# A change to a kernel

A Trainium2 kernel in Tile. Each change is traced through the code before it is run; then its result is given, and at the end why.

## The inputs

From the reference program:

~~~python
D_MODEL = 2048
BATCH = 1
SEQ = 256
DEPTH = 1
D_PLE = 256
D_MIX = D_MODEL
POOL_WIDTH = D_MIX // 2
POOL_GROUPS = 4
POOL_GC = POOL_WIDTH // POOL_GROUPS
POOL_WINDOWS = (2, 4, 8, 16)
ATTN_HEADS = 8
HEAD_DIM = 128
ATTN_WIDTH = ATTN_HEADS * HEAD_DIM
IDX_HEADS = 16
IDX_DIM = 64
TOPK_MAX = 256
N_BUCKETS = 32
MAX_DISTANCE = 128
D_FF = 5632
CONV_WIDTH = 3
Q_BLOCK = 128
EPS = 1e-6
IN_SIZES = (POOL_WIDTH, ATTN_WIDTH, ATTN_WIDTH, ATTN_WIDTH,
            IDX_HEADS * IDX_DIM, IDX_DIM, IDX_HEADS)
D_IN = sum(IN_SIZES)
kernel_name = "hymba_pool_dsa_convffn_ple"
_drawn_inputs = setup_inputs
def setup_inputs(seed: int = 0) -> dict:
    key = jax.random.key(seed)
    ks = jax.random.split(key, 20)
    f32 = jnp.float32
    nrm = lambda k, shape, scale: jax.random.normal(k, shape, f32) * scale
    return {
        "x": nrm(ks[0], (BATCH, SEQ, D_MODEL), 1.0),
        "p": nrm(ks[1], (DEPTH, BATCH, SEQ, D_PLE), 1.0),
        "g_mix": 1.0 + nrm(ks[2], (DEPTH, D_MODEL), 0.02),
        "w_in": nrm(ks[3], (DEPTH, D_MODEL, D_IN), D_MODEL ** -0.5),
        "w_pool": nrm(ks[4], (DEPTH, POOL_GROUPS, POOL_GC, POOL_GC), POOL_GC ** -0.5),
        "pool_scale": 1.0 + nrm(ks[5], (DEPTH, POOL_WIDTH), 0.02),
        "rel_bias": nrm(ks[6], (N_BUCKETS, ATTN_HEADS), 0.5),
        "w_out": nrm(ks[7], (DEPTH, D_MIX, D_MODEL), D_MIX ** -0.5),
        "g_ffn": 1.0 + nrm(ks[8], (DEPTH, D_MODEL), 0.02),
        "w_up": nrm(ks[9], (DEPTH, D_MODEL, 2 * D_FF), D_MODEL ** -0.5),
        "conv_w": 1.0 / CONV_WIDTH + nrm(ks[10], (DEPTH, CONV_WIDTH, 2 * D_FF), 0.2),
        "conv_b": nrm(ks[11], (DEPTH, 2 * D_FF), 0.01),
        "w_down": nrm(ks[12], (DEPTH, D_FF, D_MODEL), D_FF ** -0.5),
        "g_ple": 1.0 + nrm(ks[13], (DEPTH, D_MODEL), 0.02),
        "w_ple_gate": nrm(ks[14], (DEPTH, D_MODEL, D_MODEL), D_MODEL ** -0.5),
        "w_ple_proj": nrm(ks[15], (DEPTH, D_PLE, D_MODEL), D_PLE ** -0.5),
        "g_final": 1.0 + nrm(ks[16], (D_MODEL,), 0.02),
    }
def setup_inputs(seed=0):
    import zlib
    import numpy as np
    out = dict(_drawn_inputs(seed))
    spreads = {}
    factors = {'g_mix': 2.865,
     'pool_scale': 5.534,
     'g_ffn': 8.0,
     'conv_b': 22.703,
     'g_ple': 64.0,
     'g_final': 8.433}
    for name, (base, spread) in spreads.items():
        noise = np.random.default_rng([zlib.crc32(name.encode()), seed]).standard_normal(out[name].shape)
        drawn = base * np.exp(spread * noise) if base else spread * noise
        out[name] = __import__('jax').numpy.asarray(drawn.astype(out[name].dtype))
    for name, factor in factors.items():
        out[name] = (out[name] * factor).astype(out[name].dtype)
    return out
~~~

## The kernel

This version passes the check below.

~~~python
import math
from contextlib import ExitStack
import numpy as np
import concourse.bass as bass
import concourse.tile as tile
from concourse import mybir
from concourse._compat import with_exitstack
F32 = mybir.dt.float32
F32R = mybir.dt.float32r
AF = mybir.ActivationFunctionType
OP = mybir.AluOpType
AX = mybir.AxisListType
PSUM = bass.MemoryType.PSUM
DRAM = bass.MemoryType.DRAM
P = 128
S = 256
D = 2048
KT = D // P
NH = 8
IH = 16
FF = 5632
NF = FF // P
EPS = 1e-6
WINDOWS = (2, 4, 8, 16)
TOPK = 64
NEG = -3.0e38
BIG = 1.0e30
PAD = 16
C_GMIX, C_GFFN, C_GPLE, C_PS, C_CONV = 0, 16, 32, 48, 56
N_PRM = C_CONV + 2 * NF * 4
K_ACC0, K_ACC1, K_PEN0, K_PEN1, K_OH, K_INV = 0, 128, 384, 512, 768, 1152
N_CST = K_INV + 4 * PAD
@with_exitstack
def layer(ctx: ExitStack, tc: tile.TileContext, a: dict):
    nc = tc.nc
    V, A, T, G = nc.vector, nc.scalar, nc.tensor, nc.gpsimd
    cst = ctx.enter_context(tc.tile_pool(name="cst", bufs=1))
    wraw = ctx.enter_context(tc.tile_pool(name="wraw", bufs=4))
    whi = ctx.enter_context(tc.tile_pool(name="whi", bufs=3))
    wlo = ctx.enter_context(tc.tile_pool(name="wlo", bufs=3))
    tmp = ctx.enter_context(tc.tile_pool(name="tmp", bufs=2))
    dram = ctx.enter_context(tc.tile_pool(name="dram", bufs=1, space=DRAM))
    acc = ctx.enter_context(tc.tile_pool(name="acc", bufs=4, space=PSUM))
    aux = ctx.enter_context(tc.tile_pool(name="aux", bufs=4, space=PSUM))
    def unit(src, n=1024, keep=None):
        raw = wraw.tile([P, 1024], F32, name="raw")
        nc.sync.dma_start(raw[:, :n], src)
        hi = (keep or whi).tile([P, 1024], F32R, name="hi", bufs=8 if keep else None)
        A.copy(hi[:, :n], raw[:, :n])
        lo = (keep or wlo).tile([P, 1024], F32R, name="lo", bufs=8 if keep else None)
        V.tensor_sub(lo[:, :n], raw[:, :n], hi[:, :n].bitcast(F32))
        return hi, lo
    prm = cst.tile([P, N_PRM], F32, name="prm")
    nc.scalar.dma_start(prm, a["prm"])
    ident = cst.tile([P, P], F32, name="ident")
    nc.scalar.dma_start(ident, a["ident"])
    x = cst.tile([P, 2, D], F32, name="x")
    hT = cst.tile([P, KT, 2 * S], F32R, name="hT")
    rbc = cst.tile([P, S], F32, name="rbc")
    mhalf = cst.tile([P, 2], F32, name="mhalf")
    G.memset(mhalf, -0.5)
    NU = 4
    ub = cst.tile([P, NU, S + 2], F32, name="ub")
    G.memset(ub[:, :, 0:2], 0.0)
    def split(dst_hi, dst_lo, src, scale=None):
        if scale is None:
            A.copy(dst_hi, src)
            V.tensor_sub(dst_lo, src, dst_hi.bitcast(F32))
        else:
            A.activation(dst_hi, src, AF.Copy, scale=scale)
            V.scalar_tensor_tensor(dst_lo, src, scale, dst_hi.bitcast(F32),
                                   op0=OP.mult, op1=OP.subtract)
    def rstd_col(ssq, name):
        n = ssq.shape[1]
        ms = tmp.tile([P, n], F32, name="ms")
        V.tensor_scalar(ms, ssq, 1.0 / D, EPS, op0=OP.mult, op1=OP.add)
        return rstd_of(ms, name)
    def rstd_of(ms, name):
        n = ms.shape[1]
        r0 = tmp.tile([P, n], F32, name="r0")
        G.tensor_tensor(r0, ms, mhalf[:, :n], op=OP.pow)
        r1 = tmp.tile([P, n], F32, name="r1")
        V.tensor_mul(r1, r0, r0)
        V.scalar_tensor_tensor(r1, r1, -0.5, ms, op0=OP.mult, op1=OP.mult)
        r = cst.tile([P, n], F32, name=name)
        V.scalar_tensor_tensor(r, r1, 1.5, r0, op0=OP.add, op1=OP.mult)
        return r
    def rstd_rows(r):
        ps = aux.tile([P, 512], F32, name="ps")
        for t in range(2):
            T.matmul(ps[:, t * P:(t + 1) * P], r[:, t:t + 1].to_broadcast([P, P]), ident,
                     start=True, stop=True)
        V.tensor_copy(rbc, ps[:, :S])
    def cm_matmul(ps, hi, lo, act, kts, m, first, last, w0=0):
        for i, kt in enumerate(kts):
            w = slice(w0 + i * m, w0 + (i + 1) * m)
            T.matmul(ps[:m, :], hi[:, w], act[:, kt, :],
                     start=first and i == 0, stop=False)
            T.matmul(ps[:m, :S], lo[:, w], act[:, kt, :S],
                     start=False, stop=last and i == len(kts) - 1)
    def cm_tile(src, c, m=P):
        ps = acc.tile([P, 512], F32, name="pa")
        n = 8 * m
        for h in range(2):
            hi, lo = unit(src[c][:, h * n:(h + 1) * n], n)
            cm_matmul(ps, hi, lo, hT, range(8 * h, 8 * h + 8), m, h == 0, h == 1)
        return ps
    def cm_evict(dst, ps, p0=0, p1=P, rows=None):
        b = tmp.tile([P, S], F32, name="eb", bufs=3)
        A.copy(b[p0:p1], ps[p0:p1, S:])
        V.tensor_add(b[p0:p1], ps[p0:p1, :S], b[p0:p1])
        V.tensor_mul(dst, b[p0:p1], rbc[p0:p1])
    def tm_matmul(pss, hi, lo, act, kts, first, last, toks=(0, 1), n=512, w0=0):
        for i, kt in enumerate(kts):
            w = slice(w0 + i * n, w0 + (i + 1) * n)
            for t in toks:
                xh = act[:, kt, t * P:(t + 1) * P]
                xl = act[:, kt, S + t * P:S + (t + 1) * P]
                T.matmul(pss[t][:, :n], xh, hi[:, w], start=first and i == 0, stop=False)
                T.matmul(pss[t][:, :n], xh, lo[:, w], start=False, stop=False)
                T.matmul(pss[t][:, :n], xl, hi[:, w], start=False,
                         stop=last and i == len(kts) - 1)
    def to_hT(n, gcol):
        for kp in range(2):
            ps = aux.tile([P, 512], F32, name="ps")
            for j in range(2):
                kt = 4 * n + 2 * kp + j
                for t in range(2):
                    T.transpose(ps[:, j * S + t * P:j * S + (t + 1) * P],
                                x[:, t, kt * P:(kt + 1) * P], ident)
            for j in range(2):
                kt = 4 * n + 2 * kp + j
                split(hT[:, kt, :S], hT[:, kt, S:], ps[:, j * S:(j + 1) * S],
                      prm[:, gcol + kt:gcol + kt + 1])
    def add_residual(n, pss, ssq):
        for t in range(2):
            xs = x[:, t, n * 512:(n + 1) * 512]
            V.tensor_add(xs, pss[t], xs)
            sq = tmp.tile([P, 512], F32, name="sq")
            A.activation(sq, xs, AF.Square, accum_out=ssq[:, t, n:n + 1])
    def sum4(ssq):
        s = tmp.tile([P, 2], F32, name="s4")
        V.tensor_reduce(s, ssq, axis=AX.X, op=OP.add)
        return s
    ssq_f = cst.tile([P, 2, 4], F32, name="ssq_f")
    ssq_p = cst.tile([P, 2, 4], F32, name="ssq_p")
    with ExitStack() as c1:
        ar = c1.enter_context(tc.tile_pool(name="ar", bufs=1))
        catP = ar.tile([P, 8, 2 * S], F32R, name="catP")
        xr = [ar.tile([P, 8, S], F32, name="xr0", tag="tb"),
              ar.tile([P, 8, S], F32, name="xr1", tag="L1")]
        cc = ar.tile([P, N_CST], F32, name="cc")
        rb = ar.tile([32, NH], F32, name="rb")
        ssq0 = tmp.tile([P, 2, 4], F32, name="ssq0")
        ps_kw = aux.tile([P, 512], F32, name="ps")
        ps_qi = [acc.tile([P, 512], F32, name="pa") for _ in range(4)]
        for kt in range(KT):
            if kt < 2 or kt % 2 == 0:
                k1 = kt + 1 if kt < 2 else kt + 2
                nc.sync.dma_start(xr[kt // 8][:, kt % 8:(k1 - 1) % 8 + 1, :],
                                  a["xT"][:, kt:k1, :])
            hi, lo = unit(a["w_first"][kt], 592)
            split(hT[:, kt, :S], hT[:, kt, S:], xr[kt // 8][:, kt % 8, :],
                  prm[:, C_GMIX + kt:C_GMIX + kt + 1])
            cm_matmul(ps_kw, hi, lo, hT, (kt,), 80, kt == 0, kt == KT - 1, 512)
            for j in range(4):
                cm_matmul(ps_qi[j], hi, lo, hT, (kt,), P, kt == 0, kt == KT - 1, j * P)
            if kt in (6, 7):
                nc.sync.dma_start(x[:, kt - 6, :], a["x"][kt - 6])
            if kt >= 12:
                for t in range(2):
                    c = kt - 12
                    sq = tmp.tile([P, 512], F32, name="sq")
                    A.activation(sq, x[:, t, c * 512:(c + 1) * 512], AF.Square,
                                 accum_out=ssq0[:, t, c:c + 1])
        nc.scalar.dma_start(cc, a["cst"])
        nc.scalar.dma_start(rb, a["rel_bias"])
        r_mix = rstd_col(sum4(ssq0), "r_mix")
        rstd_rows(r_mix)
        kx = ar.tile([P, S], F32, name="kx")
        cm_evict(kx[0:64], ps_kw, 0, 64)
        nc.scalar.dma_start(kx[64:128], kx[0:64])
        wxT = ar.tile([P, S], F32, name="wxT")
        cm_evict(wxT[64:80], ps_kw, 64, 80)
        wx = ar.tile([P, 2, IH], F32, name="wx")
        def head_weights():
            psw = aux.tile([P, 512], F32, name="ps")
            for t in range(2):
                T.transpose(psw[:, t * IH:(t + 1) * IH], wxT[64:80, t * P:(t + 1) * P],
                            ident[64:80, 64:80])
            V.tensor_copy(wx, psw[:, :2 * IH])
        s0 = [cc[:, K_ACC0:K_ACC0 + P], cc[:, K_ACC1:K_ACC1 + S]]
        sc = [ar.tile([P, P], F32, name="sc0"), ar.tile([P, S], F32, name="sc1")]
        def query(ps):
            qx = ar.tile([P, S], F32, name="qx", bufs=5)
            cm_evict(qx, ps)
            return qx
        def score(j, qx):
            pds = [aux.tile([P, 512], F32, name="ps") for _ in range(2)]
            for e in range(2):
                q0 = slice(64 * e, 64 * e + 64)
                T.matmul(pds[e][:, :P], qx[q0, :P], kx[q0, :P], start=True, stop=True)
                T.matmul(pds[e][:, P:P + S], qx[q0, P:], kx[q0, :], start=True, stop=True)
            for e in range(2):
                h = 2 * j + e
                rl = ar.tile([P, 384], F32, name="rl", bufs=2)
                A.activation(rl, pds[e][:, :384], AF.Relu, scale=1.0 / 32.0)
                for t in range(2):
                    src = s0[t] if h == 0 else sc[t]
                    V.scalar_tensor_tensor(sc[t], rl[:, :P] if t == 0 else rl[:, P:],
                                           wx[:, t, h:h + 1], src, op0=OP.mult, op1=OP.add)
        qxs = [query(ps) for ps in ps_qi]
        qk = ar.tile([P, 2 * NH, S], F32, name="qk", tag="qkA")
        def qk_tile(j):
            cm_evict(qk[:, j, :], cm_tile(a["w_qk"], j))
        for j in range(4, IH // 2):
            ps = cm_tile(a["w_qi"], j - 4)
            qxs.append(query(ps))
            if j == 4:
                head_weights()
            score(j - 4, qxs[j - 4])
        for j in range(4):
            qk_tile(j)
            score(j + 4, qxs[j + 4])
        one = ar.tile([P, S], F32, name="one")
        G.memset(one, 1.0)
        m8, wk, cur = [], [], list(sc)
        for t in range(2):
            m8.append(ar.tile([P, 8], F32, name=f"m8{t}"))
            wk.append(ar.tile([P, P * (t + 1)], F32, name=f"wk{t}"))
        def topk_round(r, t):
            V.max(out=m8[t], in_=cur[t])
            if r < TOPK // 8 - 1:
                V.match_replace(out=wk[t], in_to_replace=m8[t], in_values=cur[t], imm_value=NEG)
                cur[t] = wk[t]
        def penalty(t):
            n = P * (t + 1)
            thr = m8[t][:, 7:8]
            gt = ar.tile([P, n], F32, name=f"gt{t}")
            cnt = ar.tile([P, 1], F32, name=f"cnt{t}")
            V.tensor_scalar(gt, sc[t], thr, None, op0=OP.is_gt, op1=OP.add, accum_out=cnt)
            need = ar.tile([P, 1], F32, name=f"need{t}")
            V.tensor_scalar(need, cnt, -1.0, float(TOPK), op0=OP.mult, op1=OP.add)
            eq = ar.tile([P, n], F32, name=f"eq{t}")
            V.tensor_scalar(eq, sc[t], thr, None, op0=OP.is_equal)
            V.tensor_tensor_scan(wk[t], one[:, :n], eq, 0.0, op0=OP.mult, op1=OP.add)
            V.scalar_tensor_tensor(eq, wk[t], need, eq, op0=OP.is_le, op1=OP.mult)
            V.tensor_add(gt, gt, eq)
            pn = ar.tile([P, n], F32, name=f"pen{t}")
            k0 = K_PEN0 if t == 0 else K_PEN1
            V.scalar_tensor_tensor(pn, gt, BIG, cc[:, k0:k0 + n], op0=OP.mult, op1=OP.add)
            return pn
        for r in range(TOPK // 8):
            qk_tile(4 + r)
            for t in range(2):
                topk_round(r, t)
        pen = []
        for t in range(2):
            qk_tile(12 + t)
            pen.append(penalty(t))
        for j in range(14, 16):
            qk_tile(j)
        psb = aux.tile([P, 512], F32, name="ps")
        T.matmul(psb[:NH, :384], rb, cc[:32, K_OH:K_OH + 384], start=True, stop=True)
        bv = ar.tile([NH, 384], F32, name="bv")
        V.tensor_copy(bv, psb[:NH, :384])
        bd = dram.tile([NH, P, 384], F32, name="bd")
        nc.scalar.dma_start(bd, bv[:, None, :].to_broadcast([NH, P, 384]))
        tb = ar.tile([P, NH, S], F32, name="tb", tag="tb")
        nc.scalar.dma_start(tb, bass.AP(tensor=bd.tensor, offset=bd.offset + 127,
                                        ap=[[383, P], [P * 384, NH], [1, S]]))
        L = [ar.tile([P, NH, P], F32, name="L0"), ar.tile([P, NH, S], F32, name="L1", tag="L1")]
        nm, sm = [], []
        for t in range(2):
            nm.append(ar.tile([P, NH], F32, name=f"nm{t}"))
            sm.append(ar.tile([P, NH], F32, name=f"sm{t}"))
        def logits(t):
            n = P * (t + 1)
            hb = 512 // n
            for h0 in range(0, NH, hb):
                pl = aux.tile([P, 512], F32, name="ps")
                for h in range(h0, h0 + hb):
                    T.matmul(pl[:, (h - h0) * n:(h - h0 + 1) * n],
                             qk[:, h, t * P:(t + 1) * P], qk[:, NH + h, :n],
                             start=True, stop=True)
                hs = slice(h0, h0 + hb)
                V.scalar_tensor_tensor(L[t][:, hs, :],
                                       pl.rearrange("p (h s) -> p h s", s=n), P ** -0.5,
                                       tb[:, hs, S - n:], op0=OP.mult, op1=OP.add)
        def softmax(t, hs):
            n = P * (t + 1)
            Lh = L[t][:, hs, :]
            V.tensor_add(Lh, Lh, pen[t][:, None, :].to_broadcast([P, hs.stop - hs.start, n]))
            V.tensor_reduce(nm[t][:, hs], Lh, axis=AX.X, op=OP.max, negate=True)
            for h in range(hs.start, hs.stop):
                A.activation(L[t][:, h, :], L[t][:, h, :], AF.Exp, bias=nm[t][:, h:h + 1],
                             accum_out=sm[t][:, h:h + 1])
            V.reciprocal(sm[t][:, hs], sm[t][:, hs])
            for h in range(hs.start, hs.stop):
                V.tensor_scalar(L[t][:, h, :], L[t][:, h, :], sm[t][:, h:h + 1], None,
                                op0=OP.mult)
        v = ar.tile([P, 2, NH * P], F32, name="v")
        for n in range(2):
            pss = [acc.tile([P, 512], F32, name="pa") for _ in range(2)]
            for g in range(8):
                hi, lo = unit(a["w_v"][n][:, g * 1024:(g + 1) * 1024])
                tm_matmul(pss, hi, lo, hT, (2 * g, 2 * g + 1), g == 0, g == 7)
                if n == 0 and g < 2:
                    logits(g)
                elif n == 0 and g >= 4:
                    softmax(0, slice(2 * (g - 4), 2 * (g - 4) + 2))
                elif n == 1 and g % 2 == 0:
                    softmax(1, slice(g, g + 2))
            for t in range(2):
                A.activation(v[:, t, n * 512:(n + 1) * 512], pss[t], AF.Copy,
                             scale=r_mix[:, t:t + 1])
        catA = ar.tile([P, NH, 2 * S], F32R, name="catA", tag="qkA")
        def transposed(h):
            pt = ar.tile([P, 2, 384], F32, name="pt", bufs=2)
            for e in range(2):
                pp = aux.tile([P, 512], F32, name="ps")
                T.transpose(pp[:, :P], L[0][:, h + e, :], ident)
                T.transpose(pp[:, P:S], L[1][:, h + e, :P], ident)
                T.transpose(pp[:, S:384], L[1][:, h + e, P:], ident)
                A.copy(pt[:, e, :], pp[:, :384])
            return pt
        def attend(h, pt):
            po = aux.tile([P, 512], F32, name="ps")
            for e in range(2):
                vs = slice((h + e) * P, (h + e + 1) * P)
                T.matmul(po[:, e * S:(e + 1) * S], v[:, 0, vs], pt[:, e, :S],
                         start=e == 0, stop=False, skip_group_check=True)
                T.matmul(po[:, e * S + P:(e + 1) * S], v[:, 1, vs], pt[:, e, S:],
                         start=False, stop=e == 1, skip_group_check=True)
            po2 = po.rearrange("p (e s) -> p e s", s=S)
            split(catA[:, h:h + 2, :S], catA[:, h:h + 2, S:], po2)
        pw = ar.tile([P, 4, 2, 2 * P], F32, name="pw", tag="tb")
        nc.scalar.dma_start(pw, a["w_pool"])
        def pooled(g, u):
            cur, w = u, 1
            while w < WINDOWS[g]:
                nx = ar.tile([P, 2, PAD + S], F32, name="pn", bufs=2)
                if 2 * w < WINDOWS[g]:
                    G.memset(nx[:, :, :PAD], 0.0)
                V.tensor_add(nx[:, :, PAD:], cur[:, :, PAD:], cur[:, :, PAD - w:PAD + S - w])
                cur, w = nx, 2 * w
            pl = ar.tile([P, 2, S], F32, name="pl", bufs=2)
            inv = cc[:, K_INV + g * PAD:K_INV + (g + 1) * PAD]
            V.tensor_mul(cur[:, :, PAD:2 * PAD], cur[:, :, PAD:2 * PAD],
                         inv[:, None, :].to_broadcast([P, 2, PAD]))
            V.scalar_tensor_tensor(pl, cur[:, :, PAD:], 1.0 / WINDOWS[g], u[:, :, PAD:],
                                   op0=OP.mult, op1=OP.subtract)
            return pl
        def pool_map(g, pl):
            po = aux.tile([P, 512], F32, name="ps")
            for d in range(2):
                for c in range(2):
                    T.matmul(po[:, d * S:(d + 1) * S], pw[:, g, c, d * P:(d + 1) * P],
                             pl[:, c, :], start=c == 0, stop=c == 1)
            for d in range(2):
                kt = 2 * g + d
                split(catP[:, kt, :S], catP[:, kt, S:], po[:, d * S:(d + 1) * S],
                      prm[:, C_PS + kt:C_PS + kt + 1])
        done = []
        for i, g in enumerate((3, 2, 1, 0)):
            u = ar.tile([P, 2, PAD + S], F32, name="pu", bufs=2)
            G.memset(u[:, :, :PAD], 0.0)
            for j in range(2):
                cm_evict(u[:, j, PAD:], cm_tile(a["w_u"], 2 * g + j))
                if j == 0:
                    pt = transposed(2 * i)
                else:
                    attend(2 * i, pt)
                    if done:
                        pool_map(*done.pop())
            done.append((g, pooled(g, u)))
        def out_units(n, pss, gs, first, last):
            for i, g in enumerate(gs):
                hi, lo = unit(a["w_out"][n][:, g * 1024:(g + 1) * 1024])
                act, k0 = (catP, 2 * g) if g < 4 else (catA, 2 * g - 8)
                tm_matmul(pss, hi, lo, act, (k0, k0 + 1), first and i == 0,
                          last and i == len(gs) - 1)
        def out_done(n, pss):
            add_residual(n, pss, ssq_f)
            to_hT(n, C_GFFN)
        for n in range(4):
            pss = [acc.tile([P, 512], F32, name="pa") for _ in range(2)]
            out_units(n, pss, (4, 5, 6), True, False)
            if n == 0:
                pool_map(*done.pop())
            out_units(n, pss, (7, 3, 2, 1, 0), False, True)
            out_done(n, pss)
    pin = ctx.enter_context(tc.tile_pool(name="pin", bufs=1))
    pr = pin.tile([P, 2, S], F32, name="pr")
    nc.scalar.dma_start(pr, a["pT"])
    pT = pin.tile([P, 2, 2 * S], F32R, name="pT")
    split(pT[:, :, :S], pT[:, :, S:], pr)
    with ExitStack() as c2:
        far = c2.enter_context(tc.tile_pool(name="far", bufs=1))
        aT = far.tile([P, NF, 2 * S], F32R, name="aT")
        r_ffn = rstd_col(sum4(ssq_f), "r_ffn")
        rstd_rows(r_ffn)
        nu = 0
        def conv(ps, c):
            nonlocal nu
            u = ub[:, nu % NU, :]
            nu += 1
            cm_evict(u[:, 2:], ps)
            k = C_CONV + 4 * c
            t = far.tile([P, S], F32, name="cv", bufs=4)
            A.activation(t, u[:, 2:], AF.Identity, bias=prm[:, k + 3:k + 4],
                         scale=prm[:, k + 2:k + 3])
            V.scalar_tensor_tensor(t, u[:, 1:S + 1], prm[:, k + 1:k + 2], t,
                                   op0=OP.mult, op1=OP.add)
            V.scalar_tensor_tensor(t, u[:, :S], prm[:, k:k + 1], t, op0=OP.mult, op1=OP.add)
            return t
        def up_pair(c, ps2):
            ts = [conv(ps2[e], 2 * c + e) for e in range(2)]
            A.activation(ts[0], ts[0], AF.Silu)
            V.tensor_mul(ts[0], ts[0], ts[1])
            split(aT[:, c, :S], aT[:, c, S:], ts[0])
        ps2 = [acc.tile([P, 512], F32, name="pa") for _ in range(2)]
        for h in range(2):
            for e in range(2):
                hi, lo = unit(a["w_up"][e][:, h * 1024:(h + 1) * 1024])
                cm_matmul(ps2[e], hi, lo, hT, range(8 * h, 8 * h + 8), P, h == 0, h == 1)
        up_pair(0, ps2)
        for c in range(1, NF):
            up_pair(c, [cm_tile(a["w_up"], 2 * c + e) for e in range(2)])
        for n in range(4):
            pss = [acc.tile([P, 512], F32, name="pa") for _ in range(2)]
            for g in range(NF // 2):
                hi, lo = unit(a["w_down"][n][:, g * 1024:(g + 1) * 1024])
                tm_matmul(pss, hi, lo, aT, (2 * g, 2 * g + 1), g == 0, g == NF // 2 - 1)
            add_residual(n, pss, ssq_p)
            to_hT(n, C_GPLE)
    with ExitStack() as c3:
        gar = c3.enter_context(tc.tile_pool(name="gar", bufs=1))
        pps = {}
        def project(n):
            pps[n] = [aux.tile([P, 512], F32, name="ps") for _ in range(2)]
            hi, lo = unit(a["w_pp"][n])
            tm_matmul(pps[n], hi, lo, pT, (0, 1), True, True)
        project(0)
        gf = gar.tile([P, D], F32, name="gf")
        nc.scalar.dma_start(gf, bass.AP(tensor=a["g_final"].tensor, offset=a["g_final"].offset,
                                        ap=[[0, P], [1, D]]))
        r_ple = rstd_col(sum4(ssq_p), "r_ple")
        gx = gar.tile([P, 2, D], F32, name="gx")
        ssq_o = gar.tile([P, 2, 5], F32, name="ssq_o")
        seen = gar.tile([P, 2], F32, name="seen")
        def finish(t, c0, n, pp, pg, slot):
            xs = x[:, t, c0:c0 + n]
            sg = gar.tile([P, 512], F32, name="sg", bufs=3)
            A.activation(sg[:, :n], pg, AF.Sigmoid, scale=r_ple[:, t:t + 1])
            V.tensor_mul(sg[:, :n], pp, sg[:, :n])
            V.tensor_add(xs, xs, sg[:, :n])
            sq = tmp.tile([P, 512], F32, name="sq")
            A.activation(sq[:, :n], xs, AF.Square, accum_out=ssq_o[:, t, slot:slot + 1])
            V.tensor_mul(gx[:, t, c0:c0 + n], xs, gf[:, c0:c0 + n])
        def store(t, slots):
            ms = gar.tile([P, 1], F32, name=f"ms{t}")
            V.tensor_scalar(ms, ssq_o[:, t, slots - 1:slots], seen[:, t:t + 1], 1.0 / D,
                            op0=OP.add, op1=OP.mult)
            r = rstd_of(ms, f"r_o{t}")
            for h in range(4):
                sl = gx[:, t, h * 512:(h + 1) * 512]
                if h % 2 == 0:
                    V.tensor_scalar(sl, sl, r, None, op0=OP.mult)
                else:
                    A.activation(sl, sl, AF.Copy, scale=r)
                eng = nc.sync if h % 2 == 0 else nc.scalar
                eng.dma_start(a["out"][t * P:(t + 1) * P, h * 512:(h + 1) * 512], sl)
        def sum_seen(t, slots):
            V.tensor_reduce(seen[:, t:t + 1], ssq_o[:, t, :slots - 1], axis=AX.X, op=OP.add)
            V.tensor_scalar(seen[:, t:t + 1], seen[:, t:t + 1], EPS * D, None, op0=OP.add)
        for n in range(3):
            pgs = [acc.tile([P, 512], F32, name="pa") for _ in range(2)]
            for g in range(8):
                hi, lo = unit(a["w_pg"][n][:, g * 1024:(g + 1) * 1024])
                tm_matmul(pgs, hi, lo, hT, (2 * g, 2 * g + 1), g == 0, g == 7)
                if g == 5:
                    project(n + 1)
            for t in range(2):
                finish(t, n * 512, 512, pps[n][t], pgs[t], n)
        sum_seen(0, 4)
        pgs = [acc.tile([P, 512], F32, name="pa") for _ in range(3)]
        ws = []
        for g in range(8):
            ws.append(unit(a["w_pg"][3][:, g * 1024:(g + 1) * 1024], keep=gar))
            tm_matmul(pgs, *ws[g], hT, (2 * g, 2 * g + 1), g == 0, g == 7, toks=(0,))
        finish(0, 1536, 512, pps[3][0], pgs[0], 3)
        store(0, 4)
        for c in range(2):
            for g in range(8):
                for i in range(2):
                    tm_matmul([None, pgs[1 + c][:, :S]], *ws[g], hT, (2 * g + i,), g + i == 0,
                              g + i == 8, toks=(1,), n=S, w0=i * 512 + c * S)
            finish(1, 1536 + c * S, S, pps[3][1][:, c * S:(c + 1) * S], pgs[1 + c][:, :S], 3 + c)
            if c == 0:
                sum_seen(1, 5)
        store(1, 5)
def _cm(w):
    k, c = w.shape
    return np.ascontiguousarray(
        w.reshape(k // P, P, c // P, P).transpose(2, 1, 0, 3).reshape(c // P, P, k))
def _tm(w, n=512):
    k, c = w.shape
    return np.ascontiguousarray(
        w.reshape(k // P, P, c // n, n).transpose(2, 1, 0, 3).reshape(c // n, P, k // P * n))
def _col(g):
    return np.asarray(g).reshape(-1, P).T
def _buckets():
    d = np.arange(S)
    big = 16 + np.floor(np.log(np.maximum(d, 1) / 16.0) / math.log(8.0) * 16 + 1e-9).astype(int)
    return np.where(d < 16, d, np.minimum(big, 31))
def _constants():
    c = np.zeros((P, N_CST), np.float32)
    p = np.arange(P)[:, None]
    s = np.arange(S)[None]
    c[:, K_ACC0:K_ACC0 + P] = np.where(s[:, :P] <= p, 0, NEG)
    c[:, K_ACC1:K_ACC1 + S] = np.where(s <= p + P, 0, NEG)
    c[:, K_PEN0:K_PEN0 + P] = np.where(s[:, :P] <= p, -BIG, -2 * BIG)
    c[:, K_PEN1:K_PEN1 + S] = np.where(s <= p + P, -BIG, -2 * BIG)
    b = _buckets()
    for i in range(384):
        c[b[max(255 - i, 0)], K_OH + i] = 1.0
    for g, w in enumerate(WINDOWS):
        c[:, K_INV + g * PAD:K_INV + (g + 1) * PAD] = (
            w / np.minimum(np.arange(PAD) + 1, w)).astype(np.float32)
    return c
def kernel(**inputs):
    import concourse.bacc as bacc
    from concourse.bass_utils import run_bass_kernel_spmd
    i = {k: np.asarray(v) for k, v in inputs.items()}
    w_in = i["w_in"][0]
    o = np.cumsum([0, 1024, 1024, 1024, 1024, 1024, 64, 16])
    order = np.arange(2 * NF).reshape(2, NF).T.reshape(-1)
    conv = np.concatenate([i["conv_w"][0], i["conv_b"]], 0)
    conv = conv.reshape(4, 2 * NF, P)[:, order].transpose(2, 1, 0).reshape(P, -1)
    arrays = {
        "prm": np.concatenate([_col(i["g_mix"]), _col(i["g_ffn"]), _col(i["g_ple"]),
                               _col(i["pool_scale"]), conv], 1),
        "ident": np.eye(P, dtype=np.float32),
        "cst": _constants(),
        "x": i["x"].reshape(2, P, D),
        "xT": i["x"][0].T.reshape(KT, P, S).transpose(1, 0, 2),
        "w_first": np.concatenate([w_in[:, o[4]:o[4] + 512], w_in[:, o[5]:o[7]]],
                                  1).reshape(KT, P, 592),
        "w_qi": _cm(w_in[:, o[4] + 512:o[5]]),
        "w_qk": _cm(w_in[:, o[1]:o[3]]),
        "w_v": _tm(w_in[:, o[3]:o[4]]),
        "w_u": _cm(w_in[:, :o[1]]),
        "w_pool": i["w_pool"][0].reshape(4, 2, P, 2 * P).transpose(2, 0, 1, 3),
        "rel_bias": i["rel_bias"],
        "w_out": _tm(i["w_out"][0]),
        "w_up": _cm(i["w_up"][0])[order],
        "w_down": _tm(i["w_down"][0]),
        "w_pg": _tm(i["w_ple_gate"][0]),
        "w_pp": _tm(i["w_ple_proj"][0]),
        "pT": i["p"][0, 0].T.reshape(2, P, S).transpose(1, 0, 2),
        "g_final": i["g_final"],
    }
    arrays = {k: np.ascontiguousarray(v) for k, v in arrays.items()}
    nc = bacc.Bacc("TRN2", target_bir_lowering=False, num_devices=1)
    aps = {k: nc.dram_tensor(f"in_{k}", v.shape, mybir.dt.from_np(v.dtype),
                             kind="ExternalInput").ap() for k, v in arrays.items()}
    aps["out"] = nc.dram_tensor("out", (S, D), F32, kind="ExternalOutput").ap()
    with tile.TileContext(nc) as tc:
        layer(tc, aps)
    r = run_bass_kernel_spmd(nc, [{f"in_{k}": v for k, v in arrays.items()}], core_ids=[0])
    return r.results[0]["out"].reshape(1, S, D)
~~~

## The check

Each version is built for the chip and then run in the instruction-level simulator with its race detector on. The run must end, and the outputs must be finite and agree with the reference within bounds. A version can fail by a data race, a semaphore race, a deadlock, NaN or inf, wrong values, a read of memory that it has not written, or a refusal by the build. The simulator fills memory that was never written with NaN and refuses most reads of bytes that still belong to an earlier tile. Tile gives a tile its slot at its first write; tiles of one tag take their slots in the order in which the code first writes them, while other ready work may be reordered; a deadlock over slots is found when the kernel is built. The race detector takes semaphore waits and drains, with what follows from them, as order. Queue order serves between TensorE's matmuls and transposes, except in the row-tile case below; on another engine it does not order a compute instruction's write after an earlier compute instruction's read, whatever the distance. It also counts as data races, when nothing orders them, two engines on one PSUM bank and 32-partition quadrant, reads included; two matmuls from different row tiles of one tiling mode into one bank and quadrant; and two Pool instructions in which different Q7 cores both read or both write the same 16 partitions, the cores being counted from each operand's start partition. A wait on an engine's compute instruction covers its earlier compute instructions. Most reads of SBUF or PSUM bytes last written under another tensor's name are refused, padding included.

## Change 1, to the kernel above

~~~diff
--- before.py
+++ after.py
@@ -26,8 +26,10 @@
 NEG = -3.0e38
 BIG = 1.0e30
 PAD = 16
+WARM = 4
+NVK = (NH * P + 80) // 3
+UNIT = 3 * NVK
 C_GMIX, C_GFFN, C_GPLE, C_PS, C_CONV = 0, 16, 32, 48, 56
-N_PRM = C_CONV + 2 * NF * 4
 K_ACC0, K_ACC1, K_PEN0, K_PEN1, K_OH, K_INV = 0, 128, 384, 512, 768, 1152
 N_CST = K_INV + 4 * PAD
 @with_exitstack
@@ -43,23 +45,27 @@
     acc = ctx.enter_context(tc.tile_pool(name="acc", bufs=4, space=PSUM))
     aux = ctx.enter_context(tc.tile_pool(name="aux", bufs=4, space=PSUM))
     def unit(src, n=1024, keep=None):
-        raw = wraw.tile([P, 1024], F32, name="raw")
+        raw = wraw.tile([P, UNIT], F32, name="raw")
         nc.sync.dma_start(raw[:, :n], src)
-        hi = (keep or whi).tile([P, 1024], F32R, name="hi", bufs=8 if keep else None)
+        hi = (keep or whi).tile([P, 1024 if keep else UNIT], F32R, name="hi", bufs=8 if keep else None)
         A.copy(hi[:, :n], raw[:, :n])
-        lo = (keep or wlo).tile([P, 1024], F32R, name="lo", bufs=8 if keep else None)
+        lo = (keep or wlo).tile([P, 1024 if keep else UNIT], F32R, name="lo", bufs=8 if keep else None)
         V.tensor_sub(lo[:, :n], raw[:, :n], hi[:, :n].bitcast(F32))
         return hi, lo
-    prm = cst.tile([P, N_PRM], F32, name="prm")
-    nc.scalar.dma_start(prm, a["prm"])
+    prm = cst.tile([P, C_CONV + S], F32, name="prm")
+    nc.sync.dma_start(prm, a["prm"])
     ident = cst.tile([P, P], F32, name="ident")
-    nc.scalar.dma_start(ident, a["ident"])
+    cnv = cst.tile([P, 2 * NF * 4], F32, name="cnv")
     x = cst.tile([P, 2, D], F32, name="x")
     hT = cst.tile([P, KT, 2 * S], F32R, name="hT")
     rbc = cst.tile([P, S], F32, name="rbc")
     mhalf = cst.tile([P, 2], F32, name="mhalf")
     G.memset(mhalf, -0.5)
     NU = 4
+    zero = rbc
+    G.memset(zero, 0.0)
+    act0 = tmp.tile([P, 2], F32, name="act0")
+    A.activation(act0, mhalf, AF.Relu)
     ub = cst.tile([P, NU, S + 2], F32, name="ub")
     G.memset(ub[:, :, 0:2], 0.0)
     def split(dst_hi, dst_lo, src, scale=None):
@@ -98,8 +104,9 @@
                      start=first and i == 0, stop=False)
             T.matmul(ps[:m, :S], lo[:, w], act[:, kt, :S],
                      start=False, stop=last and i == len(kts) - 1)
-    def cm_tile(src, c, m=P):
-        ps = acc.tile([P, 512], F32, name="pa")
+    def cm_tile(src, c, m=P, ps=None):
+        if ps is None:
+            ps = acc.tile([P, 512], F32, name="pa")
         n = 8 * m
         for h in range(2):
             hi, lo = unit(src[c][:, h * n:(h + 1) * n], n)
@@ -152,47 +159,68 @@
         cc = ar.tile([P, N_CST], F32, name="cc")
         rb = ar.tile([32, NH], F32, name="rb")
         ssq0 = tmp.tile([P, 2, 4], F32, name="ssq0")
-        ps_kw = aux.tile([P, 512], F32, name="ps")
-        ps_qi = [acc.tile([P, 512], F32, name="pa") for _ in range(4)]
+        def square_x(c):
+            for t in range(2):
+                sq = tmp.tile([P, 512], F32, name="sq")
+                A.activation(sq, x[:, t, c * 512:(c + 1) * 512], AF.Square,
+                             accum_out=ssq0[:, t, c:c + 1])
+        warm = aux.tile([P, 512], F32, name="ps")
+        pvk = [[(aux if n == 2 else acc).tile([P, 512], F32, name="ps" if n == 2 else "pa")
+                for _ in range(2)] for n in range(3)]
+        for _ in range(WARM):
+            T.matmul(warm[:, :S], zero[:, :P], zero, start=True, stop=True)
         for kt in range(KT):
-            if kt < 2 or kt % 2 == 0:
-                k1 = kt + 1 if kt < 2 else kt + 2
+            if kt == 1 or (kt and kt % 2 == 0):
+                k1 = kt + 1 if kt == 1 else kt + 2
                 nc.sync.dma_start(xr[kt // 8][:, kt % 8:(k1 - 1) % 8 + 1, :],
                                   a["xT"][:, kt:k1, :])
-            hi, lo = unit(a["w_first"][kt], 592)
-            split(hT[:, kt, :S], hT[:, kt, S:], xr[kt // 8][:, kt % 8, :],
+            hi, lo = unit(a["w_first"][kt], 3 * NVK)
+            split(hT[:, kt, :S], hT[:, kt, S:],
+                  xr[kt // 8][:, kt % 8, :] if kt else prm[:, C_CONV:],
                   prm[:, C_GMIX + kt:C_GMIX + kt + 1])
-            cm_matmul(ps_kw, hi, lo, hT, (kt,), 80, kt == 0, kt == KT - 1, 512)
-            for j in range(4):
-                cm_matmul(ps_qi[j], hi, lo, hT, (kt,), P, kt == 0, kt == KT - 1, j * P)
-            if kt in (6, 7):
-                nc.sync.dma_start(x[:, kt - 6, :], a["x"][kt - 6])
-            if kt >= 12:
-                for t in range(2):
-                    c = kt - 12
-                    sq = tmp.tile([P, 512], F32, name="sq")
-                    A.activation(sq, x[:, t, c * 512:(c + 1) * 512], AF.Square,
-                                 accum_out=ssq0[:, t, c:c + 1])
-        nc.scalar.dma_start(cc, a["cst"])
-        nc.scalar.dma_start(rb, a["rel_bias"])
+            for n in range(3):
+                tm_matmul(pvk[n], hi, lo, hT, (kt,), kt == 0, kt == KT - 1, n=NVK, w0=n * NVK)
+            if kt == 3:
+                nc.sync.dma_start(ident, a["ident"])
+            if kt in (7, 9, 11, 13):
+                c = (kt - 7) // 2
+                cs = slice(c * 512, (c + 1) * 512)
+                nc.sync.dma_start(x[:, :, cs], a["x"][:, :, cs])
+            if kt in (11, 13, 15):
+                square_x((kt - 11) // 2)
+        square_x(3)
+        nc.sync.dma_start(cc, a["cst"])
+        nc.sync.dma_start(rb, a["rel_bias"])
+        nc.sync.dma_start(cnv, a["conv"])
         r_mix = rstd_col(sum4(ssq0), "r_mix")
         rstd_rows(r_mix)
+        kd = ar.tile([P, 2, 2, 64], F32, name="kd")
+        wx = ar.tile([P, 2, IH], F32, name="wx")
+        v = ar.tile([P, 2, NH * P], F32, name="v")
+        for t in range(2):
+            rt = r_mix[:, t:t + 1]
+            for e in range(2):
+                A.activation(kd[:, t, e, :], pvk[2][t][:, NVK - 80:NVK - 16], AF.Copy, scale=rt)
+            A.activation(wx[:, t, :], pvk[2][t][:, NVK - 16:NVK], AF.Copy, scale=rt)
+        for n in range(3):
+            w = NVK if n < 2 else NVK - 80
+            for t in range(2):
+                vs = v[:, t, n * NVK:n * NVK + w]
+                if t == 0:
+                    A.activation(vs, pvk[n][t][:, :w], AF.Copy, scale=r_mix[:, t:t + 1])
+                else:
+                    V.tensor_scalar(vs, pvk[n][t][:, :w], r_mix[:, t:t + 1], None, op0=OP.mult)
         kx = ar.tile([P, S], F32, name="kx")
-        cm_evict(kx[0:64], ps_kw, 0, 64)
-        nc.scalar.dma_start(kx[64:128], kx[0:64])
-        wxT = ar.tile([P, S], F32, name="wxT")
-        cm_evict(wxT[64:80], ps_kw, 64, 80)
-        wx = ar.tile([P, 2, IH], F32, name="wx")
-        def head_weights():
-            psw = aux.tile([P, 512], F32, name="ps")
+        def index_keys():
+            ps = aux.tile([P, 512], F32, name="ps")
             for t in range(2):
-                T.transpose(psw[:, t * IH:(t + 1) * IH], wxT[64:80, t * P:(t + 1) * P],
-                            ident[64:80, 64:80])
-            V.tensor_copy(wx, psw[:, :2 * IH])
+                T.transpose(ps[:, t * P:(t + 1) * P], kd[:, t, :, :].rearrange("p e d -> p (e d)"),
+                            ident)
+            V.tensor_copy(kx, ps[:, :S])
         s0 = [cc[:, K_ACC0:K_ACC0 + P], cc[:, K_ACC1:K_ACC1 + S]]
         sc = [ar.tile([P, P], F32, name="sc0"), ar.tile([P, S], F32, name="sc1")]
         def query(ps):
-            qx = ar.tile([P, S], F32, name="qx", bufs=5)
+            qx = ar.tile([P, S], F32, name="qx", bufs=3)
             cm_evict(qx, ps)
             return qx
         def score(j, qx):
@@ -209,19 +237,30 @@
                     src = s0[t] if h == 0 else sc[t]
                     V.scalar_tensor_tensor(sc[t], rl[:, :P] if t == 0 else rl[:, P:],
                                            wx[:, t, h:h + 1], src, op0=OP.mult, op1=OP.add)
-        qxs = [query(ps) for ps in ps_qi]
         qk = ar.tile([P, 2 * NH, S], F32, name="qk", tag="qkA")
         def qk_tile(j):
             cm_evict(qk[:, j, :], cm_tile(a["w_qk"], j))
-        for j in range(4, IH // 2):
-            ps = cm_tile(a["w_qi"], j - 4)
+        qxs = []
+        for j in range(IH // 2):
+            ps = aux.tile([P, 512], F32, name="ps") if j == 0 else None
+            ps = cm_tile(a["w_qi"], j, ps=ps)
+            if j == 0:
+                index_keys()
             qxs.append(query(ps))
-            if j == 4:
-                head_weights()
-            score(j - 4, qxs[j - 4])
-        for j in range(4):
+            if j >= 2:
+                score(j - 2, qxs[j - 2])
+        for j in range(2):
             qk_tile(j)
-            score(j + 4, qxs[j + 4])
+            score(j + 6, qxs[j + 6])
+        psb = aux.tile([P, 512], F32, name="ps")
+        T.matmul(psb[:NH, :384], rb, cc[:32, K_OH:K_OH + 384], start=True, stop=True)
+        bv = ar.tile([NH, 384], F32, name="bv")
+        V.tensor_copy(bv, psb[:NH, :384])
+        bd = dram.tile([NH, P, 384], F32, name="bd")
+        nc.scalar.dma_start(bd, bv[:, None, :].to_broadcast([NH, P, 384]))
+        tb = ar.tile([P, NH, S], F32, name="tb", tag="tb")
+        nc.scalar.dma_start(tb, bass.AP(tensor=bd.tensor, offset=bd.offset + 127,
+                                        ap=[[383, P], [P * 384, NH], [1, S]]))
         one = ar.tile([P, S], F32, name="one")
         G.memset(one, 1.0)
         m8, wk, cur = [], [], list(sc)
@@ -236,12 +275,12 @@
         def penalty(t):
             n = P * (t + 1)
             thr = m8[t][:, 7:8]
-            gt = ar.tile([P, n], F32, name=f"gt{t}")
+            gt = ar.tile([P, n], F32, name=f"gt{t}", tag="gt")
             cnt = ar.tile([P, 1], F32, name=f"cnt{t}")
             V.tensor_scalar(gt, sc[t], thr, None, op0=OP.is_gt, op1=OP.add, accum_out=cnt)
             need = ar.tile([P, 1], F32, name=f"need{t}")
             V.tensor_scalar(need, cnt, -1.0, float(TOPK), op0=OP.mult, op1=OP.add)
-            eq = ar.tile([P, n], F32, name=f"eq{t}")
+            eq = ar.tile([P, n], F32, name=f"eq{t}", tag="eq")
             V.tensor_scalar(eq, sc[t], thr, None, op0=OP.is_equal)
             V.tensor_tensor_scan(wk[t], one[:, :n], eq, 0.0, op0=OP.mult, op1=OP.add)
             V.scalar_tensor_tensor(eq, wk[t], need, eq, op0=OP.is_le, op1=OP.mult)
@@ -250,43 +289,22 @@
             k0 = K_PEN0 if t == 0 else K_PEN1
             V.scalar_tensor_tensor(pn, gt, BIG, cc[:, k0:k0 + n], op0=OP.mult, op1=OP.add)
             return pn
-        for r in range(TOPK // 8):
-            qk_tile(4 + r)
-            for t in range(2):
-                topk_round(r, t)
-        pen = []
-        for t in range(2):
-            qk_tile(12 + t)
-            pen.append(penalty(t))
-        for j in range(14, 16):
-            qk_tile(j)
-        psb = aux.tile([P, 512], F32, name="ps")
-        T.matmul(psb[:NH, :384], rb, cc[:32, K_OH:K_OH + 384], start=True, stop=True)
-        bv = ar.tile([NH, 384], F32, name="bv")
-        V.tensor_copy(bv, psb[:NH, :384])
-        bd = dram.tile([NH, P, 384], F32, name="bd")
-        nc.scalar.dma_start(bd, bv[:, None, :].to_broadcast([NH, P, 384]))
-        tb = ar.tile([P, NH, S], F32, name="tb", tag="tb")
-        nc.scalar.dma_start(tb, bass.AP(tensor=bd.tensor, offset=bd.offset + 127,
-                                        ap=[[383, P], [P * 384, NH], [1, S]]))
         L = [ar.tile([P, NH, P], F32, name="L0"), ar.tile([P, NH, S], F32, name="L1", tag="L1")]
         nm, sm = [], []
         for t in range(2):
             nm.append(ar.tile([P, NH], F32, name=f"nm{t}"))
             sm.append(ar.tile([P, NH], F32, name=f"sm{t}"))
-        def logits(t):
+        def logits(t, h0):
             n = P * (t + 1)
             hb = 512 // n
-            for h0 in range(0, NH, hb):
-                pl = aux.tile([P, 512], F32, name="ps")
-                for h in range(h0, h0 + hb):
-                    T.matmul(pl[:, (h - h0) * n:(h - h0 + 1) * n],
-                             qk[:, h, t * P:(t + 1) * P], qk[:, NH + h, :n],
-                             start=True, stop=True)
-                hs = slice(h0, h0 + hb)
-                V.scalar_tensor_tensor(L[t][:, hs, :],
-                                       pl.rearrange("p (h s) -> p h s", s=n), P ** -0.5,
-                                       tb[:, hs, S - n:], op0=OP.mult, op1=OP.add)
+            pl = aux.tile([P, 512], F32, name="ps")
+            for h in range(h0, h0 + hb):
+                T.matmul(pl[:, (h - h0) * n:(h - h0 + 1) * n],
+                         qk[:, 2 * h, t * P:(t + 1) * P], qk[:, 2 * h + 1, :n],
+                         start=True, stop=True)
+            hs = slice(h0, h0 + hb)
+            V.scalar_tensor_tensor(L[t][:, hs, :], pl.rearrange("p (h s) -> p h s", s=n), P ** -0.5,
+                                   tb[:, hs, S - n:], op0=OP.mult, op1=OP.add)
         def softmax(t, hs):
             n = P * (t + 1)
             Lh = L[t][:, hs, :]
@@ -299,21 +317,20 @@
             for h in range(hs.start, hs.stop):
                 V.tensor_scalar(L[t][:, h, :], L[t][:, h, :], sm[t][:, h:h + 1], None,
                                 op0=OP.mult)
-        v = ar.tile([P, 2, NH * P], F32, name="v")
-        for n in range(2):
-            pss = [acc.tile([P, 512], F32, name="pa") for _ in range(2)]
-            for g in range(8):
-                hi, lo = unit(a["w_v"][n][:, g * 1024:(g + 1) * 1024])
-                tm_matmul(pss, hi, lo, hT, (2 * g, 2 * g + 1), g == 0, g == 7)
-                if n == 0 and g < 2:
-                    logits(g)
-                elif n == 0 and g >= 4:
-                    softmax(0, slice(2 * (g - 4), 2 * (g - 4) + 2))
-                elif n == 1 and g % 2 == 0:
-                    softmax(1, slice(g, g + 2))
+        for r in range(TOPK // 8):
+            qk_tile(2 + r)
             for t in range(2):
-                A.activation(v[:, t, n * 512:(n + 1) * 512], pss[t], AF.Copy,
-                             scale=r_mix[:, t:t + 1])
+                topk_round(r, t)
+        pen = []
+        for t in range(2):
+            qk_tile(10 + t)
+            pen.append(penalty(t))
+        for j in range(12, 16):
+            qk_tile(j)
+            if j >= 14:
+                h0 = 4 * (j - 14)
+                logits(0, h0)
+                softmax(0, slice(h0, h0 + 4))
         catA = ar.tile([P, NH, 2 * S], F32R, name="catA", tag="qkA")
         def transposed(h):
             pt = ar.tile([P, 2, 384], F32, name="pt", bufs=2)
@@ -361,19 +378,25 @@
                 kt = 2 * g + d
                 split(catP[:, kt, :S], catP[:, kt, S:], po[:, d * S:(d + 1) * S],
                       prm[:, C_PS + kt:C_PS + kt + 1])
-        done = []
+        done, pts = [], {}
         for i, g in enumerate((3, 2, 1, 0)):
             u = ar.tile([P, 2, PAD + S], F32, name="pu", bufs=2)
             G.memset(u[:, :, :PAD], 0.0)
             for j in range(2):
                 cm_evict(u[:, j, PAD:], cm_tile(a["w_u"], 2 * g + j))
-                if j == 0:
-                    pt = transposed(2 * i)
+                if i < 2:
+                    h0 = 4 * i + 2 * j
+                    logits(1, h0)
+                    softmax(1, slice(h0, h0 + 2))
                 else:
-                    attend(2 * i, pt)
-                    if done:
-                        pool_map(*done.pop())
+                    h0 = 4 * (i - 2) + 2 * j
+                    pts[h0] = transposed(h0)
+                    if h0:
+                        attend(h0 - 2, pts[h0 - 2])
+                if j == 1 and done:
+                    pool_map(*done.pop())
             done.append((g, pooled(g, u)))
+        attend(6, pts[6])
         def out_units(n, pss, gs, first, last):
             for i, g in enumerate(gs):
                 hi, lo = unit(a["w_out"][n][:, g * 1024:(g + 1) * 1024])
@@ -385,10 +408,10 @@
             to_hT(n, C_GFFN)
         for n in range(4):
             pss = [acc.tile([P, 512], F32, name="pa") for _ in range(2)]
-            out_units(n, pss, (4, 5, 6), True, False)
+            out_units(n, pss, (3, 2, 1), True, False)
             if n == 0:
                 pool_map(*done.pop())
-            out_units(n, pss, (7, 3, 2, 1, 0), False, True)
+            out_units(n, pss, (4, 5, 6, 7, 0), False, True)
             out_done(n, pss)
     pin = ctx.enter_context(tc.tile_pool(name="pin", bufs=1))
     pr = pin.tile([P, 2, S], F32, name="pr")
@@ -406,13 +429,13 @@
             u = ub[:, nu % NU, :]
             nu += 1
             cm_evict(u[:, 2:], ps)
-            k = C_CONV + 4 * c
+            k = 4 * c
             t = far.tile([P, S], F32, name="cv", bufs=4)
-            A.activation(t, u[:, 2:], AF.Identity, bias=prm[:, k + 3:k + 4],
-                         scale=prm[:, k + 2:k + 3])
-            V.scalar_tensor_tensor(t, u[:, 1:S + 1], prm[:, k + 1:k + 2], t,
+            A.activation(t, u[:, 2:], AF.Identity, bias=cnv[:, k + 3:k + 4],
+                         scale=cnv[:, k + 2:k + 3])
+            V.scalar_tensor_tensor(t, u[:, 1:S + 1], cnv[:, k + 1:k + 2], t,
                                    op0=OP.mult, op1=OP.add)
-            V.scalar_tensor_tensor(t, u[:, :S], prm[:, k:k + 1], t, op0=OP.mult, op1=OP.add)
+            V.scalar_tensor_tensor(t, u[:, :S], cnv[:, k:k + 1], t, op0=OP.mult, op1=OP.add)
             return t
         def up_pair(c, ps2):
             ts = [conv(ps2[e], 2 * c + e) for e in range(2)]
@@ -540,16 +563,16 @@
     conv = conv.reshape(4, 2 * NF, P)[:, order].transpose(2, 1, 0).reshape(P, -1)
     arrays = {
         "prm": np.concatenate([_col(i["g_mix"]), _col(i["g_ffn"]), _col(i["g_ple"]),
-                               _col(i["pool_scale"]), conv], 1),
+                               _col(i["pool_scale"]), i["x"][0].T[:P]], 1),
+        "conv": conv,
         "ident": np.eye(P, dtype=np.float32),
         "cst": _constants(),
-        "x": i["x"].reshape(2, P, D),
+        "x": i["x"].reshape(2, P, D).transpose(1, 0, 2),
         "xT": i["x"][0].T.reshape(KT, P, S).transpose(1, 0, 2),
-        "w_first": np.concatenate([w_in[:, o[4]:o[4] + 512], w_in[:, o[5]:o[7]]],
-                                  1).reshape(KT, P, 592),
-        "w_qi": _cm(w_in[:, o[4] + 512:o[5]]),
-        "w_qk": _cm(w_in[:, o[1]:o[3]]),
-        "w_v": _tm(w_in[:, o[3]:o[4]]),
+        "w_first": np.concatenate([w_in[:, o[3]:o[4]], w_in[:, o[5]:o[7]]],
+                                  1).reshape(KT, P, 3 * NVK),
+        "w_qi": _cm(w_in[:, o[4]:o[5]]),
+        "w_qk": _cm(w_in[:, o[1]:o[3]])[np.arange(2 * NH).reshape(2, NH).T.reshape(-1)],
         "w_u": _cm(w_in[:, :o[1]]),
         "w_pool": i["w_pool"][0].reshape(4, 2, P, 2 * P).transpose(2, 0, 1, 3),
         "rel_bias": i["rel_bias"],
~~~

### Trace

1. Hunks in order.
 - Constants: `WARM`, `NVK=(1024+80)//3=368`, `UNIT=1104`; `N_PRM` goes.
 - `unit`: wider `raw`, `hi`, `lo`, except kept ones. `prm` becomes 312 columns and holds the first k-tile of x; new `cnv`; DMAs move to sync.
 - `zero = rbc`, Pool memset, dummy `act0`.
 - `cm_tile` accepts a given PSUM tile.
 - First loop: v, index key and head weights token-major, in six banks (four `pa`, two `ps`), plus `warm`; x loaded in column chunks.
 - `kd`, `wx`, `v` evicted with `r_mix`; `index_keys` transposes. `qx` has 3 bufs.
 - Index queries all through `w_qi`; bias table moved earlier; `gt`, `eq` tags shared; logits split by heads; q and k tiles interleaved.
 - Attention t=1 logits move into the pool loop; `attend` lags by one; `out_units` reordered.
 - Conv reads `cnv`; host arrays follow.

2. Host shapes. `o=[0,1024,2048,3072,4096,5120,5184,5200]`. `w_first` is v (3072:4096) and 5120:5200, so 1104 columns, reshaped to (16,128,1104). `prm` is 16+16+16+8+256 = 312 = `C_CONV + S`. `conv` is [128,352], matching `cnv`; `k = 4 * c` ends at 4·87+3 = 351. `x` becomes (128,2,2048), matching `x[:, :, cs]`. All agree.

3. First loop. At kt=0 the source is `prm[:, C_CONV:]`, written by the first sync DMA. kt=1 loads slot 1:2; kt=2 loads 2:4; kt=8 loads 0:2 of `xr1`; kt=14 loads 6:8. `xr0[:,0,:]` is never written; is it read? Only `if kt else prm[...]` selects a source, so no. `w0+i*n` with one kt gives 0, 368, 736, the last ending at 1104, inside `UNIT`. Each output has 368 fp32 columns, inside one bank. Start is at kt=0 on the first of three matmuls, stop at kt=15; the six groups have separate banks, so no start clears another group's written-bits.
 x chunks arrive at kt 7, 9, 11, 13; `square_x` runs 0, 1, 2 at kt 11, 13, 15 and 3 after the loop. All eight `ssq0` columns are written before `sum4`.

4. Warm-up. `G.memset(zero, 0.0)` writes all of `rbc` before the four matmuls read it. `rstd_rows` later rewrites `rbc` by `V.tensor_copy`, a tracked write-after-read on one tile. `warm` is never read, so its slot frees after the fourth matmul. `act0` reads `mhalf`, set by Pool before. Pool memsets all start at partition 0, so cores align.

5. Evictions. Block n=2 covers columns 736:1104: v 736:1024 is 288 = `NVK - 80` wide, key 288:352, weights 352:368. `v` gets 0:368, 368:736, 736:1024, all 1024. ACT and DVE both read `pvk[2][1]`; the Trainium skill's page on PSUM says reads of one bank by two engines collide too, but Tile serializes same-bank accesses of two engines within a tensor. Token-major data needs a per-token scale, and tokens are on partitions, so `scale=r_mix[:, t:t+1]` is right.
 `kd[:, t]` is [128 tokens, (2,64)]; its transpose puts the key on rows 0:64 and again on 64:128, the layout that `qx[q0]` against `kx[q0]` needs. `ident` arrives by the DMA at kt=3.

6. PSUM slots. `ps` first writes: warm, pvk[2][0], pvk[2][1], `rstd_rows`, then query tile 0 (warm's slot, free at once), then `index_keys`. The latter needs one of the earlier slots freed by the evictions or the `rbc` copy; these rest on `r_mix`, which comes from ssq0 and no PSUM tile. Query tile 1 takes a `pa` freed by the v evictions. No cycle.

7. Query ring of 3. j=2 creates q2 and scores q0; j=3 takes q0's slot; j=7 creates q7 and scores q5. The next loop scores 6 and 7. Each reuse follows its last reader in the code.

8. q/k interleave. The permutation is [0,8,1,9,...], so tile 2h is q of head h and 2h+1 its k, as `logits` reads. Counts: 2 + 8 + 2 + 4 = 16. At j=14, heads 0..3 use tiles 0..7; at j=15, heads 4..7 use up to 15. In the pool loop i=0,1 give h0 = 0,2,4,6 with `hb=2`. `pen` is complete before any softmax. The tags `gt` and `eq` are reused only after `pen0` has read `gt`.

9. Tag `tb`. xr0's last read is kt=7, so the moved `tb` load is safe. But `nc.scalar.dma_start(pw, ...)` now stands before the `logits(1,...)` that read `tb`, with one slot shared. Can this lock? The pw write waits for tb's release after `logits(1,6)` at i=1, j=1. The first reader of `pw` is `pool_map` at the same trip, after that logits in the code. `logits(1,h0)` needs qk, tb and a `ps` slot; every `ps` tile written earlier belongs to work without `pw`. So no logits depends on pw, and other ready work may pass the blocked DMA. It closes provided that the scheduler does not hold ACT for it; the stated reordering says so.

10. Tag `qkA`. `catA` is first written by `attend(0)` at i=2, j=1, after the last logits at i=1. `L1` is first written by `logits(1,0)`, long after xr1. `pt` has 2 slots: transposed(4) comes after attend(0), transposed(6) after attend(2), and attend(6) follows the loop. `pl`: pool_map of the previous g precedes the next `pooled`. `pool_map` of g=0 at n=0 precedes unit 0, now last; units 3, 2, 1 read catP written at i=1..3. The start and stop flags fall on the first of unit 3 and the last of unit 0.

11. Space at the widest point, the `ar` scope, 32-byte padding.
 - `cst`: 1248+512+1408+16384+32768+1024+32+4128+64+160 = 57728.
 - weights: 4·4416+6·4416 = 44160.
 - `tmp`: 3072+4096+384 = 7552. Sum 109440.
 - `ar`: catP 16384, tb 8192, L1 8192, cc 4864, rb 32, kd 1024, wx 128, v 8192, kx 1024, sc 1536, qx 3072, rl 3072, qkA 16384, one 1024, m8 64, wk 1536, gt and eq 2048, pen 1536, counts 128, bv 1536, L0 4096, nm and sm 128, pt 6144, pu 4352, pn 4352, pl 4096 = 103136.
 The total is 212576 against 208 KiB = 212992: 416 bytes left. The skill's SBUF page gives the usable size only as about 208 KiB, so this fits narrowly. The `far` scope: 109440+6144+94208 = 209792, which fits.

12. Numerics. The three-product split in `tm_matmul` equals what `cm_matmul` formed (hi·xh, hi·xl, lo·xh), so top-k scores change only by fp32 rounding.

13. Weighing. No wrong index, unwritten read or unordered access was found. The two remaining risks are a build refusal over 416 bytes and a slot deadlock over `pw`. The riskiest new access is the `pw` load in tb's slot; it closes because every `logits(1, h0)` precedes the first `pool_map` and needs nothing from `pw`. A pass is forecast.

Verdict before the run: it passes the check (chance of passing: 78 in 100).

### Result

The version passed the check.

## Why change 1 passed

A near version was refused by the build:

~~~text
ValueError: Not enough space for pool "ar" with 101.71875 kb per partition, max_allocated=0 in MemoryType.SB. There was 100.96875 kb per partition left
  Pool allocated at kernel.py:155
  line 593, in kernel: layer(tc, aps)
~~~

From that version to this one:

~~~diff
--- before.py
+++ after.py
@@ -48,7 +48,7 @@
         raw = wraw.tile([P, UNIT], F32, name="raw")
         nc.sync.dma_start(raw[:, :n], src)
-        hi = (keep or whi).tile([P, UNIT], F32R, name="hi", bufs=8 if keep else None)
+        hi = (keep or whi).tile([P, 1024 if keep else UNIT], F32R, name="hi", bufs=8 if keep else None)
         A.copy(hi[:, :n], raw[:, :n])
-        lo = (keep or wlo).tile([P, UNIT], F32R, name="lo", bufs=8 if keep else None)
+        lo = (keep or wlo).tile([P, 1024 if keep else UNIT], F32R, name="lo", bufs=8 if keep else None)
         V.tensor_sub(lo[:, :n], raw[:, :n], hi[:, :n].bitcast(F32))
         return hi, lo
@@ -276,10 +276,10 @@
             n = P * (t + 1)
             thr = m8[t][:, 7:8]
-            gt = ar.tile([P, n], F32, name=f"gt{t}")
+            gt = ar.tile([P, n], F32, name=f"gt{t}", tag="gt")
             cnt = ar.tile([P, 1], F32, name=f"cnt{t}")
             V.tensor_scalar(gt, sc[t], thr, None, op0=OP.is_gt, op1=OP.add, accum_out=cnt)
             need = ar.tile([P, 1], F32, name=f"need{t}")
             V.tensor_scalar(need, cnt, -1.0, float(TOPK), op0=OP.mult, op1=OP.add)
-            eq = ar.tile([P, n], F32, name=f"eq{t}")
+            eq = ar.tile([P, n], F32, name=f"eq{t}", tag="eq")
             V.tensor_scalar(eq, sc[t], thr, None, op0=OP.is_equal)
             V.tensor_tensor_scan(wk[t], one[:, :n], eq, 0.0, op0=OP.mult, op1=OP.add)
~~~

The tightest place is SBUF space in the `ar` scope. Pools opened earlier stay reserved, and `ar` must fit in what is left. The message gives that as 100.96875 kb, or 103392 bytes per partition; the near version asked for 101.71875 kb, or 104160 bytes, so it was 768 over.

The lines that prevent this are `name=f"gt{t}", tag="gt"` and `name=f"eq{t}", tag="eq"`. Without the tags, each name keeps its own slot: 512 and 1024 bytes for `gt`, and the same for `eq`. With `bufs=1`, a shared tag holds one slot of 1024 bytes each. That saves 1024 bytes, so `ar` needs 103136 and 256 remain. Sharing is sound because `penalty(0)` makes its last reads of `gt` and `eq` before `penalty(1)` first writes them; Tile orders the reuse.

The `1024 if keep else UNIT` lines do not alter `ar`. They keep sixteen kept tiles in `gar` 320 bytes smaller each, 5120 in all. With `gar` at 96416 bytes and the other open pools at about 115584, the passing version has roughly 832 spare, so the wide form would likely be refused there next (not run).

The rule, that pools must fit in the remaining partition bytes, comes from the message.

On a chip. No chip run of this version is shown, and a pass in the simulator leaves that open.

The trace in hindsight. The forecast was right. Step 11 decided it: its 103136 bytes for `ar` equals the message's 104160 less the 1024 saved by the tags.

Step 11 is false in "416 bytes left": the message leaves 103392, so 256 remain. Its "208 KiB = 212992" is likewise too high: its own 109440 plus 103392 gives 212832. Step 13 repeats "416 bytes". The Trainium skill says only ≈208 KiB, so there is no conflict.

The pass settles the slot doubts over `pw` in step 9 and over `ps` in step 6 for this build. Step 9 rested on the check's statement that other ready work may be reordered, here past the waiting ACT DMA. Step 11 never printed the `gar` sum, though calling `ar` the widest holds.

To carry over. When a change widens tiles or adds names in a nearly full pool, add up each scope in bytes with tag sharing counted, and leave room below the nominal 208 KiB, since the builder's figure here was about 160 bytes lower.
